# A change to a kernel

A Trainium2 kernel in Tile. Each change is traced through the code before it is run; then its result is given, and at the end why.

## The inputs

From the reference program:

~~~python
D_MODEL = 1024
BATCH = 1
SEQ = 256
DEPTH = 2
GRID_W = 64
CTX_LEN = 256
N_GROUPS = 4
GROUP_W = D_MODEL // 4
MIX_W = 4 * GROUP_W
SUB_W = GROUP_W // N_GROUPS
CHUNK = 128
POOL_WINDOWS = (2, 4, 8, 16)
MLA_HEADS = 4
QK_NOPE = 64
QK_ROPE = 32
V_HEAD = 64
QK_HEAD = QK_NOPE + QK_ROPE
Q_LORA = 3 * D_MODEL // 16
KV_LORA = D_MODEL // 8
ROPE_BASE = 10000.0
Q_BLOCK = 128
D_FF = 7 * D_MODEL // 2
N_EXPERTS = 8
TOP_K = 2
N_ADA = 6
EPS = 1e-6
N_DENSE = (DEPTH + 1) // 2
N_MOE = DEPTH // 2
OFF_A = 0
OFF_B = OFF_A + 2 * GROUP_W
OFF_CQ = OFF_B + GROUP_W
OFF_CKV = OFF_CQ + Q_LORA
OFF_CKR = OFF_CKV + KV_LORA
OFF_D = OFF_CKR + QK_ROPE
IN_W = OFF_D + GROUP_W
kernel_name = 'hybrid_parallel_groups_dit_block'
_drawn_inputs = setup_inputs
def setup_inputs(seed: int = 0) -> dict:
    key = jax.random.key(seed)
    ks = iter(jax.random.split(key, 40))
    def nrm(shape, scale):
        return jax.random.normal(next(ks), shape, jnp.float32) * scale
    def gain(shape, noise=0.02):
        return 1.0 + nrm(shape, noise)
    D = D_MODEL
    return {
        'x': nrm((BATCH, SEQ, D), 1.0),
        'c': nrm((BATCH, D), 1.0),
        'ctx': nrm((BATCH, CTX_LEN, D), 1.0),
        'c_ctx': nrm((D,), 1.0),
        'ada_w': nrm((DEPTH, D, N_ADA * D), 0.5 * D ** -0.5),
        'ada_b': nrm((DEPTH, N_ADA * D), 0.02),
        'norm1_g': gain((DEPTH, D)),
        'w_in': nrm((DEPTH, D, IN_W), D ** -0.5),
        'gmlp_norm_g': gain((DEPTH, GROUP_W)),
        'spatial_w': nrm((DEPTH, N_GROUPS, CHUNK, CHUNK), CHUNK ** -0.5),
        'spatial_b': gain((DEPTH, N_GROUPS, CHUNK)),
        'pool_w': nrm((DEPTH, N_GROUPS, SUB_W, SUB_W), SUB_W ** -0.5),
        'pool_scale': gain((DEPTH, GROUP_W), 0.1),
        'q_norm_g': gain((DEPTH, Q_LORA)),
        'w_uq': nrm((DEPTH, Q_LORA, MLA_HEADS * QK_HEAD), Q_LORA ** -0.5),
        'kv_norm_g': gain((DEPTH, KV_LORA)),
        'w_ukv': nrm((DEPTH, KV_LORA, MLA_HEADS * (QK_NOPE + V_HEAD)), KV_LORA ** -0.5),
        'qk_q_g': gain((DEPTH, QK_HEAD)),
        'qk_k_g': gain((DEPTH, QK_HEAD)),
        'fourier_w': nrm((DEPTH, GROUP_W, GROUP_W), GROUP_W ** -0.5),
        'w_out': nrm((DEPTH, MIX_W, D), MIX_W ** -0.5),
        'norm2_g': gain((DEPTH, D)),
        'ffn_w_gate': nrm((N_DENSE, D, D_FF), D ** -0.5),
        'ffn_w_up': nrm((N_DENSE, D, D_FF), D ** -0.5),
        'ffn_w_down': nrm((N_DENSE, D_FF, D), D_FF ** -0.5),
        'router_w': nrm((N_MOE, D, N_EXPERTS), D ** -0.5),
        'moe_w_gate': nrm((N_MOE, N_EXPERTS, D, D_FF), D ** -0.5),
        'moe_w_up': nrm((N_MOE, N_EXPERTS, D, D_FF), D ** -0.5),
        'moe_w_down': nrm((N_MOE, N_EXPERTS, D_FF, D), D_FF ** -0.5),
    }
def setup_inputs(seed=0):
    import zlib
    import numpy as np
    out = dict(_drawn_inputs(seed))
    spreads = {}
    factors = {'ctx': 5.045,
     'norm1_g': 4.306,
     'gmlp_norm_g': 8.0,
     'spatial_b': 8.0,
     'pool_scale': 2.672,
     'q_norm_g': 8.0,
     'kv_norm_g': 8.0,
     'qk_q_g': 8.0,
     'qk_k_g': 8.0,
     'norm2_g': 3.465}
    for name, (base, spread) in spreads.items():
        noise = np.random.default_rng([zlib.crc32(name.encode()), seed]).standard_normal(out[name].shape)
        drawn = base * np.exp(spread * noise) if base else spread * noise
        out[name] = jnp.asarray(drawn.astype(out[name].dtype))
    for name, factor in factors.items():
        out[name] = (out[name] * factor).astype(out[name].dtype)
    return out
~~~

## The kernel

This version passes the check below. Parts that the changes do not touch are left out, as marked.

~~~python
from contextlib import ExitStack
import numpy as np
import concourse.bass as bass
import concourse.bacc as bacc
import concourse.tile as tile
from concourse import mybir
from concourse.bass_utils import run_bass_kernel_spmd
F32 = mybir.dt.float32
F32R = mybir.dt.float32r
I32 = mybir.dt.int32
AF = mybir.ActivationFunctionType
ALU = mybir.AluOpType
AX = mybir.AxisListType
PSUM = bass.MemoryType.PSUM
D = 1024
T = 256
KT = 8
FF = 3584
NCH = 14
# ... lines 20 to 24 left out
for _n, _w in (("ident", 128), ("ones", 1), ("sel", 8), ("neghalf", 8), ("tri", 128), ("iota", 128), ("iota64", 128),
# ... lines 26 to 31 left out
for _n, _w in (("n1g", 8), ("n2g", 8), ("adab", 48), ("gmlp", 2), ("pscale", 2), ("qg", 2), ("kvg", 1)):
# ... lines 33 to 42 left out
def _consts():
# ... lines 44 to 46 left out
    put("ident", np.eye(128))
# ... lines 48 to 54 left out
    put("cs256", np.concatenate([np.cos(ang[:, 0::2]), np.sin(ang[:, 0::2]), np.cos(ang[:, 1::2]),
# ... lines 56 to 65 left out
    cosf = np.stack([cos, cos], axis=2).reshape(2, 128, 32)
    sinf = np.stack([-sin, sin], axis=2).reshape(2, 128, 32)
    put("cos", cosf.transpose(1, 0, 2).reshape(128, 64))
    put("sin", sinf.transpose(1, 0, 2).reshape(128, 64))
# ... lines 70 to 75 left out
    put("invc", ic.transpose(1, 0, 2).reshape(128, 512))
    e = np.arange(8)
    put("lt8", (e[None, :] < e[:, None]).astype(np.float32).reshape(1, 64))
    put("neghalf", -0.5)
    return c
def _pt(v):
    return v.reshape(-1, 128).T
def _layout(i):
    a = {}
    a["cst"] = _consts()
    a["cT"] = np.stack([_pt(i["c"][0]), _pt(i["c_ctx"])], axis=2).reshape(128, 16)
    tok = np.concatenate([i["x"][0], i["ctx"][0]], axis=0)
    a["xT"] = tok.reshape(2, 256, 8, 128).transpose(0, 3, 2, 1).reshape(2, 128, 2048)
    for l in range(2):
# ... lines 90 to 97 left out
        ps("adab", _pt(i["ada_b"][l]))
# ... lines 99 to 104 left out
        kv = i["w_ukv"][l].reshape(128, 4, 2, 64).transpose(0, 2, 1, 3).reshape(128, 512)
# ... lines 106 to 110 left out
        pb("ws", i["spatial_w"][l].transpose(2, 0, 1).reshape(128, 512))
        bs = np.repeat(i["spatial_b"][l].reshape(2, 2, 1, 128), 64, axis=2).reshape(2, 128, 128)
        pb("bs", bs.transpose(1, 0, 2).reshape(128, 256))
# ... lines 114 to 117 left out
        pb("wp", wp.reshape(128, 256))
        pb("wf", i["fourier_w"][l].reshape(2, 128, 256).transpose(1, 0, 2).reshape(128, 512))
        if l == 1:
            pb("rw", i["router_w"][0].reshape(8, 128, 8).transpose(1, 0, 2).reshape(128, 64))
# ... lines 122 to 126 left out
        cat = np.concatenate(cols, axis=1)
        wi = np.empty((5, 128, 2048), np.float32)
        cat = cat.reshape(8, 128, 5, 256)
        for u in range(5):
            c5 = cat[:, :, u]
            if u < 3:
                wi[u] = c5.reshape(8, 128, 2, 128).transpose(1, 2, 0, 3).reshape(128, 2048)
            else:
                wi[u] = c5.transpose(1, 0, 2).reshape(128, 2048)
        a[f"win{l}"] = wi
        a[f"wcq{l}"] = w[:, 768:896].reshape(8, 128, 128).transpose(1, 0, 2).reshape(128, 1024)
        w = i["w_out"][l]
        if l == 0:
            w = w.reshape(8, 128, 4, 2, 128).transpose(2, 1, 3, 0, 4)
# ... lines 141 to 147 stand in the diff
        o = np.empty((n, NCH, 3, 128, 2048), np.float32)
        if fm:
            for q, w in enumerate((g, u)):
                w = w.reshape(n, 8, 128, NCH, 2, 128).transpose(0, 3, 2, 4, 1, 5)
                o[:, :, q] = w.reshape(n, NCH, 128, 2048)
        else:
            w = np.stack([g, u]).reshape(2, n, 2, 4, 128, NCH, 256).transpose(1, 5, 2, 4, 3, 0, 6)
            o[:, :, :2] = w.reshape(n, NCH, 2, 128, 2048)
        o[:, :, 2] = d.reshape(n, NCH, 2, 128, 1024).transpose(0, 1, 3, 2, 4).reshape(n, NCH, 128, 2048)
        return o.reshape(n * NCH * 3, 128, 2048)
    a["ffn"] = units(i["ffn_w_gate"], i["ffn_w_up"], i["ffn_w_down"], True)
    a["moe"] = units(i["moe_w_gate"][0], i["moe_w_up"][0], i["moe_w_down"][0], False)
    return {k: np.ascontiguousarray(v, dtype=np.float32) for k, v in a.items()}
def build(tc, I, out):
    nc = tc.nc
    V, S, G, PE = nc.vector, nc.scalar, nc.gpsimd, nc.tensor
# ... lines 164 to 169 left out
    sm, sm_close = pool("sm", bufs=4, side="left")
    wps = []
    turns = {"raw": 0, "split": 0, "unit": 0}
    def weights(name, nraw, nw):
        wps.append((*pool(name, bufs=2, side="left"), nraw, nw))
# ... lines 175 to 184 left out
    def raw_unit(src, n=2048):
        turns["unit"] += 1
        i = turns["unit"] % (len(more) + sum(w[2] for w in wps))
        if i < len(more):
            r = more[i]()
            if isinstance(r, list):
                for k, h in enumerate(r):
                    nc.sync.dma_start(h, src[:, k * 1024:k * 1024 + 1024])
                return r
        else:
            wp, bufs = ring("raw")
            r = wp.tile([128, n], F32, tag="raw", bufs=bufs, name="raw")
        newest[:] = [nc.sync.dma_start(r, src).ins]
        return r
    def split(r):
        wp, bufs = ring("split")
        hi = wp.tile([128, 1024], F32R, tag="wh", bufs=bufs, name="wh")
        S.activation(hi, r, AF.Copy)
        lo = wp.tile([128, 1024], F32R, tag="wl", bufs=bufs, name="wl")
        V.tensor_tensor(out=lo, in0=r, in1=hi.bitcast(F32), op=ALU.subtract)
        return hi, lo
    def halves(src, n=2048):
        r = raw_unit(src, n)
        return [split(h) for h in (r if isinstance(r, list) else [r[:, a:a + 1024] for a in range(0, n, 1024)])]
    def mm3(o, wh, wl, rh, rl, start, stop, **kw):
        PE.matmul(o, wh, rh, start=start, stop=False, **kw)
        PE.matmul(o, wh, rl, start=False, stop=False, **kw)
        PE.matmul(o, wl, rh, start=False, stop=stop, **kw)
    def hilo(hi, lo, src):
        S.activation(hi, src, AF.Copy)
        V.tensor_tensor(out=lo, in0=src, in1=hi.bitcast(F32), op=ALU.subtract)
# ... lines 216 to 224 left out
    nc.sync.dma_start(cT, I["cT"])
    nc.sync.dma_start(cst[:, :early], I["cst"][:, :early])
    nc.sync.dma_start(prs[0], I["prs0"])
    def load_prb(l):
        prb[l] = per.tile([128, NPRB], F32, tag="prb", name=f"prb{l}")
        nc.sync.dma_start(prb[l], I[f"prb{l}"])
    def ps_(l, n, a=0, w=1):
        return prs[l][:, PRS[n][0] + a:PRS[n][0] + a + w]
    def pb_(l, n):
        return prb[l][:, PRB[n][0]:PRB[n][1]]
    ident = C("ident")
    ones = C("ones")
    ada = [per.tile([128, 48, 2], F32, name=f"ada{l}") for l in range(2)]
    c32 = per.tile([128, 8, 32], F32, name="c32")
    V.memset(c32, 0.0)
    S.activation(c32[:, :, 0:2], cT, AF.Silu)
    def adav(l, j, kt, s):
        return ada[l][:, j * 8 + kt, s:s + 1]
# ... lines 243 to 245 left out
    def temps(name, **bufs):
        nonlocal tp_close, tq_close
        if tp_close is not None:
            tp_close()
            tq_close()
        tq, tq_close = pool(name + "q", bufs=1, side="right")
        tm, tp_close = pool(name, bufs=1, side="right")
        NB.update(bufs)
        tp.update({k: tq if k in ("t1", "t2") else tm for k in bufs})
    def t8(name, dt=F32R, shape=(128, 8, 256)):
        return a8.tile(list(shape), dt, tag="a8", name=name)
    def tt(tag, name, shape, dt=F32):
        return tp[tag].tile(list(shape), dt, tag=tag, bufs=NB[tag], name=name)
    def t4(name, shape=(128, 4, 256)):
        return tt("t4", name, shape)
    def t3(name):
        return tt("t3", name, (128, 2, 4, 96))
    def t2(name, shape=(128, 2, 256), dt=F32):
        return tt("t2", name, shape, dt)
    def t1(name, shape=(128, 256)):
        return tt("t1", name, shape)
    def ta(name, shape=(128, 256)):
        return tt("ta", name, shape)
# ... lines 269 to 306 stand in the diff
        n = len(ss)
        ps = PS()
        for kt in range(8):
            j = kt % 4
            for i, s in enumerate(ss):
                sq = t1("sq")
                S.activation(sq, xs[s][:, kt], AF.Square)
                PE.matmul(ps[32 * j:32 * j + 32, i * 256:i * 256 + 256], ones.to_broadcast([128, 32]), sq, start=kt < 4 and i == 0,
                          stop=kt >= 4 and i == n - 1, tile_position=(0, 32 * j), skip_group_check=True)
        sb = t2("ssb", (128, 512))
        S.activation(sb[:, :n * 256], ps[:, :n * 256], AF.Copy)
        pt = PS()
        for t in range(2 * n):
            PE.matmul(pt[:, t:t + 1], sb[:, t * 128:t * 128 + 128], C("sel", 0, 1), start=True, stop=True)
        r = rstd(pt[:, :2 * n], 2 * n, D)
        R = []
        for i in range(n):
            pr = PS()
            for t in range(2):
                PE.transpose(pr[:, t * 128:t * 128 + 128], r[:, 2 * i + t:2 * i + t + 1].to_broadcast([128, 128]), ident)
            R.append(tt("R", "R", (128, 256)))
            S.activation(R[i], pr[:, :256], AF.Copy)
# ... lines 329 to 335 stand in the diff
            t_ = t1("nm")
            V.scalar_tensor_tensor(t_, xs[s][:, kt], g[:, i:i + 1], R, op0=ALU.mult, op1=ALU.mult)
            sh = adav(l, jsh, kt, s)
            S.activation(hi[:, kt], t_, AF.Identity, bias=sh)
            if lo is not None:
                V.scalar_tensor_tensor(lo[:, kt], t_, sh, hi[:, kt].bitcast(F32), op0=ALU.add, op1=ALU.subtract)
    ALL = list(range(8))
    def fm(w, xhl, n=256, kts=range(8), ps=None):
        ps = PW() if ps is None else ps
        last = len(xhl) - 1
        for kt in kts:
# ... lines 347 to 351 left out
    def tm(ws, xhl):
        pss = [PW() for _ in xhl]
# ... lines 354 to 365 left out
    def kv_in(l, st, ps_ckv, ps_g1, c0):
        st.ckvg = ta("ckvg")
        S.activation(st.ckvg, ps_ckv[:, c0:c0 + 256], AF.Copy, scale=ps_(l, "kvg"))
        sq = ta("ckvs")
        S.activation(sq, ps_ckv[:, c0:c0 + 256], AF.Square)
        st.g1 = ta("g1")
        V.tensor_copy(st.g1[64:96], ps_g1[64:96, c0:c0 + 256])
        ss = PS()
# ... lines 374 to 376 left out
        kp = PS()
        st.k = t3("k")
        for t in range(2):
            PE.transpose(kp[:, 32 * t:32 * t + 32], st.g1[64:96, t * 128:t * 128 + 128], ident[64:96, 64:96])
        for t in range(2):
            V.tensor_copy(st.k[:, t, :, 64:96], kp[:, None, 32 * t:32 * t + 32].to_broadcast([128, 4, 32]))
    def q_in1(l, st, ps_g1, c0):
        st.cq1s = ta("cq1s", (64, 256))
        S.activation(st.cq1s, ps_g1[:64, c0:c0 + 256], AF.Square)
        st.cq1g = ta("cq1g", (64, 256))
        V.tensor_scalar(st.cq1g, ps_g1[:64, c0:c0 + 256], ps_(l, "qg", 1)[:64], None, op0=ALU.mult)
    def q_in0(l, st, ps_cq, c0):
        sq = ta("cq0s")
        S.activation(sq, ps_cq[:, c0:c0 + 256], AF.Square)
        st.cq0g = ta("cq0g")
        S.activation(st.cq0g, ps_cq[:, c0:c0 + 256], AF.Copy, scale=ps_(l, "qg", 0))
        ss = PS()
# ... lines 394 to 397 left out
    def headnorm(z, g, rope):
        zf = z.rearrange("p t h d -> p (t h) d")
        sq = t3("hsq").rearrange("p t h d -> p (t h) d")
        S.activation(sq, zf, AF.Square)
        ss = sm.tile([128, 8], F32, tag="hss", name="hss")
        V.tensor_reduce(out=ss, in_=sq, axis=AX.X, op=ALU.add)
        r = rstd(ss, 8, 96)
        V.tensor_tensor(out=zf, in0=zf, in1=r[:, :, None].to_broadcast([128, 8, 96]), op=ALU.mult)
        V.tensor_tensor(out=zf, in0=zf, in1=g[:, None, :].to_broadcast([128, 8, 96]), op=ALU.mult)
        if rope:
            for t in range(2):
# ... lines 409 to 413 left out
                w = ta("rp", (128, 4, 32))
                w4 = w.rearrange("p h (a b f) -> p h a b f", a=2, b=2)
                for b in range(2):
                    V.tensor_tensor(out=w4[:, :, :, b, :], in0=z4[:, :, :, 1 - b, :],
                                    in1=s4[:, None, :, b, :].to_broadcast([128, 4, 2, 8]), op=ALU.mult)
                V.tensor_tensor(out=zr, in0=zr, in1=co[:, None, :].to_broadcast([128, 4, 32]), op=ALU.mult)
                V.tensor_tensor(out=zr, in0=zr, in1=w, op=ALU.add)
    def head_t(z, name, scale=1.0):
        dst = t4(name, (96, 4, 256))
        for h2 in range(2):
            ps = PS()
            pv = ps.rearrange("p (h t) -> p h t", h=2)
            for h in range(2):
                for t in range(2):
                    PE.transpose(pv[:96, h, t * 128:t * 128 + 128], z[:, t, 2 * h2 + h, :], ident)
            S.activation(dst[:, 2 * h2:2 * h2 + 2, :], pv[:96], AF.Copy, scale=scale)
        return dst
    def kv_up(l, st, rope):
        r, k = st.kr, st.k
        st.v = tt("v", "v", (128, 2, 256))
        for t in range(2):
            ps = PS()
            PE.matmul(ps, st.ckvg[:, t * 128:t * 128 + 128], pb_(l, "wukv"), start=True, stop=True)
            S.activation(k[:, t, :, :64], ps[:, :256].rearrange("p (h d) -> p h d", h=4), AF.Copy,
# ... lines 438 to 441 left out
    def q_up(l, st, rope):
        r = st.qr
        q = t3("q")
        for t in range(2):
            ps = PS()
            PE.matmul(ps[:, :384], st.cq0g[:, t * 128:t * 128 + 128], pb_(l, "wuq0"), start=True, stop=False)
            PE.matmul(ps[:, :384], st.cq1g[:, t * 128:t * 128 + 128], pb_(l, "wuq1")[:64], start=False, stop=True)
            S.activation(q[:, t].rearrange("p h d -> p (h d)"), ps[:, :384], AF.Copy, scale=r[:, t:t + 1])
        headnorm(q, pb_(l, "gq"), rope)
        st.qT = head_t(q, "qT", SCALE)
    def attend(st, keys):
        nk = 2 * len(keys)
        pts = {}
        def soft(h, t):
            sc = PSC()
            for i, ks in enumerate(keys):
                PE.matmul(sc[:, i * 256:i * 256 + 256], st.qT[:, h, t * 128:t * 128 + 128], ks.kT[:, h, :],
                          start=True, stop=True)
            m = sm.tile([128, 6], F32, tag="mx", bufs=6, name="mx")
            V.tensor_reduce(out=m[:, 0:1], in_=sc[:, :nk * 128], axis=AX.X, op=ALU.max, negate=True)
            p = tb("p")
            S.activation(p[:, :nk * 128], sc[:, :nk * 128], AF.Exp, bias=m[:, 0:1], accum_out=m[:, 1:2])
            V.reciprocal(m[:, 2:3], m[:, 1:2])
            V.tensor_scalar(p[:, :nk * 128], p[:, :nk * 128], m[:, 2:3], None, op0=ALU.mult)
            tr = PTR()
            for k in range(nk):
                PE.transpose(tr[:, k * 128:k * 128 + 128], p[:, k * 128:k * 128 + 128], ident)
            pts[h] = tb("pt", (128, 4, 128))
            S.activation(pts[h][:, :nk], tr.rearrange("p (k q) -> p k q", k=4)[:, :nk], AF.Copy)
        def soft2(pr, t):
            sc = PSC()
            for j in range(2):
                PE.matmul(sc[:, j * 256:j * 256 + 256], st.qT[:, 2 * pr + j, t * 128:t * 128 + 128],
                          keys[0].kT[:, 2 * pr + j, :], start=True, stop=True)
            m = sm.tile([128, 6], F32, tag="mx", bufs=6, name="mx")
            V.tensor_reduce(out=m[:, 0:2], in_=sc.rearrange("p (j k) -> p j k", j=2), axis=AX.X, op=ALU.max,
                            negate=True)
            p = tb("p")
            for j in range(2):
                a = slice(j * 256, j * 256 + 256)
                S.activation(p[:, a], sc[:, a], AF.Exp, bias=m[:, j:j + 1], accum_out=m[:, 2 + j:3 + j])
            V.reciprocal(m[:, 4:6], m[:, 2:4])
            p2 = p.rearrange("p (j k) -> p j k", j=2)
            V.tensor_tensor(out=p2, in0=p2, in1=m[:, 4:6, None].to_broadcast([128, 2, 256]), op=ALU.mult)
            tr = PTR()
            for k in range(4):
                PE.transpose(tr[:, k * 128:k * 128 + 128], p[:, k * 128:k * 128 + 128], ident)
            pt = tb("pt", (128, 4, 128))
            S.activation(pt.rearrange("p k q -> p (k q)"), tr, AF.Copy)
# ... lines 491 to 503 left out
        for pr in range(2):
            for t in range(2):
                if nk == 2:
                    steps.append(lambda pr=pr, t=t: (soft2(pr, t), mix(pr, t)))
                    continue
                steps.append(lambda pr=pr, t=t: soft(2 * pr, t))
                steps.append(lambda pr=pr, t=t: (soft(2 * pr + 1, t), mix(pr, t)))
# ... lines 511 to 527 left out
    def gate_mix(l, st):
        ss = sm.tile([128, 2], F32, tag="vss", name="vss")
        for t in range(2):
            S.activation(t1("vsq"), st.va[:, t], AF.Square, accum_out=ss[:, t:t + 1])
# ... lines 532 to 536 left out
        for b in range(2):
            ps = PS()
# ... lines 539 to 543 left out
            y = t1("ya", (128, 2, 128))
            V.scalar_tensor_tensor(y, ps[:, :256].rearrange("p (t c) -> p t c", t=2), ps_(l, "gmlp", b),
                                   bs[:, b, None, :].to_broadcast([128, 2, 128]), op0=ALU.mult, op1=ALU.add)
# ... lines 547 to 549 left out
    def pool_mix(l, st):
        z = st.z
        inv = C("invc").rearrange("p (b t) -> p b t", b=2)
        s2 = t2("s2", (128, 2, 272))
        s4 = t2("s4", (128, 2, 272))
        s8 = s2[:, 1]
        V.tensor_tensor(out=s2[:, :, 1:272], in0=z[:, :, 0:271], in1=z[:, :, 1:272], op=ALU.add)
        V.tensor_tensor(out=s4[:, :, 2:271], in0=s2[:, :, 1:270], in1=s2[:, :, 3:272], op=ALU.add)
        d = t2("df")
        V.tensor_tensor(out=d[:64, 0], in0=s2[:64, 0, 8:264], in1=inv[:64, 0], op=ALU.mult)
        V.tensor_tensor(out=d[64:, 0], in0=s4[64:, 0, 8:264], in1=inv[64:, 0], op=ALU.mult)
        V.tensor_tensor(out=s8[:, 4:269], in0=s4[:, 1, 2:267], in1=s4[:, 1, 6:271], op=ALU.add)
        V.tensor_tensor(out=d[64:, 1], in0=s8[64:, 4:260], in1=s8[64:, 12:268], op=ALU.add)
        V.tensor_tensor(out=d[64:, 1], in0=d[64:, 1], in1=inv[64:, 1], op=ALU.mult)
        V.tensor_tensor(out=d[:64, 1], in0=s8[:64, 8:264], in1=inv[:64, 1], op=ALU.mult)
        V.tensor_tensor(out=d, in0=d, in1=z[:, :, 8:264], op=ALU.subtract)
        wpl = pb_(l, "wp").rearrange("p (b d) -> p b d", b=2)
        for b in range(2):
            ps = PS()
            PE.matmul(ps[:, :256], wpl[:, b, :], d[:, b], start=True, stop=True)
            sc = ps_(l, "pscale", b)
            S.activation(st.mh[:, 2 + b], ps[:, :256], AF.Copy, scale=sc)
            V.scalar_tensor_tensor(st.ml[:, 2 + b], ps[:, :256], sc, st.mh[:, 2 + b].bitcast(F32), op0=ALU.mult,
                                   op1=ALU.subtract)
    def fourier_in(st, pz):
        zd = st.zd = t2("zd")
        z0 = t1("z0")
        S.activation(z0, pz[:, :256], AF.Copy)
        V.tensor_tensor(out=zd[:, 0], in0=z0, in1=pz[:, 256:], op=ALU.add)
        V.tensor_tensor(out=zd[:, 1], in0=z0, in1=pz[:, 256:], op=ALU.subtract)
    def fourier_mix(l, st):
        cs = C("cs256").rearrange("p (t f) -> p t f", t=2)
        y = t2("fy")
        for b in range(2):
            ps = PS()
            for t in range(2):
                PE.matmul(ps[:, t * 256:t * 256 + 256], st.zd[:, t, b * 128:b * 128 + 128], cs[:, t, :], start=True, stop=True)
            a = t2("fa", (128, 2, 128, 2))
            S.activation(a, ps.rearrange("p (r c j) -> p c j r", r=2, c=2), AF.Copy)
            p2 = PS()
# ... lines 590 to 593 left out
        for b in range(2):
            ps = PS()
# ... lines 596 to 598 left out
    def wout(l, s, st):
        def step(u):
            for m, w in enumerate(halves(I[f"wout{l}"][u])):
                d = 2 * u + m
                ps = PW()
# ... lines 604 to 607 left out
                V.scalar_tensor_tensor(x, ps[:, :256], adav(l, 2, d, s), x, op0=ALU.mult, op1=ALU.add)
        return [lambda u=u: step(u) for u in range(4)]
    KORD = [6, 7, 0, 1, 2, 3, 4, 5]
    def u_out(st, b, ps, c0):
        if b == 0:
            st.u = t2("u")
        S.activation(st.u[:, b], ps[:, c0:c0 + 256], AF.Gelu_apprx_tanh)
    def v_out(st, ps):
        st.va = t2("va")
        S.activation(st.va.rearrange("p t f -> p (t f)"), ps, AF.Gelu_apprx_tanh)
    def z_out(st, b, ps, c0):
        if b == 0:
            st.z = t2("z", (128, 2, 272))
            V.memset(st.z[:, :, 0:8], 0.0)
            V.memset(st.z[:, :, 264:272], 0.0)
        V.tensor_copy(st.z[:, b, 8:264], ps[:, c0:c0 + 256])
# ... lines 624 to 630 stand in the diff
    pq, pq_close = pool("pq0", bufs=1, space=PSUM)
    PB = lambda: pb.tile([128, 512], F32, tag="b", name="b")
    turn = [0]
    def PS():
        turn[0] += 1
        return PB() if turn[0] % 5 > 2 else pq.tile([128, 512], F32, tag="b0", bufs=3, name="b0")
    PSC = PTR = lambda: PS()
    PW = lambda: pq.tile([128, 512], F32, tag="w", bufs=3, name="w")
    x_, c_ = St(), St()
    for s in (0, 1):
        nc.sync.dma_start(xs[s], I["xT"][s])
    big = lambda: [t8("adaw", F32, (128, 2048))]
    adaw[0] = ada0_load(0, big())
    adaw[4] = ada0_load(4, big())
    rw0 = t8("rw0", F32, (128, 2048))
    nc.sync.dma_start(rw0, I["win0"][0])
    adaw[1] = ada0_load(1, [t4("adaw", (128, 1024)) for _ in range(2)])
    for u in (5, 2, 6):
        adaw[u] = ada0_load(u)
    adaw[3] = ada0_load(3, [t2("adaw", (128, 512)) for _ in range(4)])
    adaw[7] = ada0_load(7, [tt(k, "adaw", (128, 512)) for k in ("v", "v", "tb", "tb")])
    R = stats(0, 1)
    ada0_unit(0)
    ada0_unit(4)
    xhl = [(t8("xh0"), t8("xl0")), (t8("xh1"), t8("xl1"))]
    for a in range(4):
        if a:
            with tc.high_priority():
                ada0_unit(a)
                ada0_unit(4 + a)
        for s in (1, 0):
            modulate(0, "n1g", 0, 1, s, R[s], [2 * a, 2 * a + 1], *xhl[s])
        if a == 0:
            ws = [split(rw0[:, 0:1024]), split(rw0[:, 1024:2048])]
            pckv, pg1 = PW(), PW()
        fm(ws[0], xhl, kts=[2 * a, 2 * a + 1], ps=pckv)
        fm(ws[1], xhl, kts=[2 * a, 2 * a + 1], ps=pg1)
    nc.sync.dma_start(cst[:, early:], I["cst"][:, early:])
    load_prb(0)
    def w0_u():
        for b, w in enumerate(halves(I["win0"][1])):
# ... lines 672 to 674 left out
    def w0_v():
        pv = tm(halves(I["win0"][3]), xhl)
        v_out(x_, pv[0])
        v_out(c_, pv[1])
    def w0_z():
        pz = [fm(w, xhl) for w in halves(I["win0"][2])]
# ... lines 681 to 683 left out
    def w0_d():
        pd = tm(halves(I["win0"][4]), xhl)
        fourier_in(x_, pd[0])
        fourier_in(c_, pd[1])
    kv_in(0, c_, pckv, pg1, 256)
    kv_in(0, x_, pckv, pg1, 0)
    kv_up(0, c_, False)
    for st, c0 in ((x_, 0), (c_, 256)):
        q_in1(0, st, pg1, c0)
    pcq = fm(halves(I["wcq0"], 1024)[0], xhl)
    kv_up(0, x_, True)
# ... lines 695 to 703 stand in the diff
    new_mix(c_)
    w_ = wout(0, 0, x_)
    merge([lambda: fourier_mix(0, c_), w_[0], lambda: gate_mix(0, c_)] + w_[1:] + [lambda: pool_mix(0, c_)],
          attend(c_, [c_]))
    fhl = (t8("fh"), t8("fl"))
    modulate(0, "n2g", 3, 4, 0, stats(0), ALL, *fhl)
    for f in wout(0, 1, c_):
# ... lines 711 to 717 stand in the diff
        nc.sync.dma_start(r, src)
        return r
    nc.sync.dma_start(prs[1], I["prs1"])
# ... lines 721 to 745 stand in the diff
        def down(c, hh, hl):
            for m, wd in enumerate(halves(I["ffn"][3 * c + 2])):
                for d in range(8):
                    a = slice(d * 128, d * 128 + 128)
                    o = acc[d // 2][:, (d % 2) * 256:(d % 2) * 256 + 256]
                    last = c == NCH - 1 and m == 1
                    first = c == 0 and m == 0 and d % 2 == 0
                    mm3(o, wd[0][:, a], wd[1][:, a], hh[m], hl[m], first, last and d % 2 == 1,
                        skip_group_check=True)
        prev = None
        for c in range(NCH):
            for f in extra.get(c, []):
                f()
            rg = raw_unit(I["ffn"][3 * c])
            ru = raw_unit(I["ffn"][3 * c + 1])
            hh, hl = [], []
            for m in range(2):
# ... lines 763 to 771 left out
                hh.append(fp.tile([128, 256], F32R, tag="hh", bufs=3, name="hh"))
                hl.append(fp.tile([128, 256], F32R, tag="hl", bufs=3, name="hl"))
# ... lines 774 to 776 left out
            prev = (hh, hl)
        down(NCH - 1, *prev)
        for d in range(8):
            x = xs[s][:, d]
            V.scalar_tensor_tensor(x, acc[d // 2][:, (d % 2) * 256:(d % 2) * 256 + 256], adav(0, 5, d, s), x,
                                   op0=ALU.mult, op1=ALU.add)
    fc = []
    def norm2_c():
        fc.extend((t8("fh"), t8("fl")))
        modulate(0, "n2g", 3, 4, 1, stats(1), ALL, *fc)
    ex0 = {c: [] for c in range(NCH)}
# ... lines 788 to 794 stand in the diff
    load_prb(1)
    x1, c1 = St(), St()
    xhl = []
    def l1_norm():
        xhl.append((t8("xh"), t8("xl")))
        modulate(1, "n1g", 0, 1, 0, stats(0), ALL, *xhl[0])
    def l1_kv():
        new_mix(x1)
        ws = halves(I["win1"][0])
        pckv, pg1 = fm(ws[0], xhl), fm(ws[1], xhl)
# ... lines 805 to 807 left out
    def l1_q():
        pcq = fm(halves(I["wcq1"], 1024)[0], xhl)
        q_in0(1, x1, pcq, 0)
        q_up(1, x1, True)
    def l1_f():
        fourier_in(x1, tm(halves(I["win1"][4]), xhl)[0])
        fourier_mix(1, x1)
    def l1_u():
        for b, w in enumerate(halves(I["win1"][1])):
            u_out(x1, b, fm(w, xhl), 0)
    def l1_v():
        v_out(x1, tm(halves(I["win1"][3]), xhl)[0])
        gate_mix(1, x1)
    def l1_z():
        for b, w in enumerate(halves(I["win1"][2])):
# ... lines 823 to 825 left out
    for c, f in ((0, l1_norm), (3, l1_kv), (4, l1_q)):
        ex1[c].append(f)
    for u in range(8, 24):
        ex1[u - 10 if u > 11 else u - 8].append(lambda u=u: ada1_unit(u))
# ... lines 830 to 835 left out
    TB = lambda name, shape: te.tile(list(shape), F32, tag="tb", name=name)
# ... lines 837 to 840 left out
    def PS():
        turn[0] += 1
        return PSC() if turn[0] % 2 else PTR()
    chain = PS
# ... lines 845 to 849 left out
    PW = fill
    def filler(f):
        def run():
            nonlocal PS
            PS = fill
            f()
            PS = chain
        return run
    chl = [tuple(t8(n, F32R, (128, 8, 258)) for n in ("xh", "xl"))]
    ch, cl = chl[0]
    gc = sm.tile([128, 8], F32, tag="gc", bufs=1, name="gc")
    V.scalar_tensor_tensor(gc, ada[1][:, 8:16, 1], 1.0, ps_(1, "n1g", 0, 8), op0=ALU.add, op1=ALU.mult)
    hilo(ch[:, :, 256:258], cl[:, :, 256:258], ada[1][:, 0:8, 1:2].to_broadcast([128, 8, 2]))
    for kt in range(8):
        g = gc[:, kt:kt + 1]
        S.activation(ch[:, kt, :256], xs[1][:, kt], AF.Copy, scale=g)
# ... lines 866 to 869 left out
    ws = halves(I["win1"][0])
    PW = chain
    pg1, pckv = fm(ws[1], chl, 258), fm(ws[0], chl, 258)
    PW = fill
    cc = [t1("cc") for _ in range(2)]
    for b, (ps, a, z) in enumerate(((pckv, 0, 128), (pg1, 64, 96))):
        V.tensor_tensor(out=cc[b][a:z], in0=ps[a:z, :256], in1=Rc[a:z], op=ALU.mult)
        V.tensor_scalar(cc[b][a:z], cc[b][a:z], ps[a:z, 256:257], None, op0=ALU.add)
# ... lines 878 to 883 left out
    def wout1(u, m, kt):
        if not wacc:
            wacc.extend(pq.tile([128, 512], F32, tag=f"acc{i}", name=f"acc{i}") for i in range(4))
        if m == 0:
            wraw[u] = raw_unit(I["wout1"][u])
# ... lines 889 to 893 left out
    def masks(gm, slots, numbers="iota"):
# ... lines 895 to 898 left out
    g2 = sm.tile([128, 8], F32, tag="g2", bufs=1, name="g2")
    V.scalar_tensor_tensor(g2, ada[1][:, 32:40, 0], 1.0, ps_(1, "n2g", 0, 8), op0=ALU.add, op1=ALU.mult)
    rw = pb_(1, "rw").rearrange("p (k e) -> p k e", k=8)
    V.tensor_tensor(out=c32[:, :, 0:8], in0=rw, in1=g2[:, :, None].to_broadcast([128, 8, 8]), op=ALU.mult)
    ps = fill()
    for kt in range(8):
        PE.matmul(ps[:, 0:8], adav(1, 3, kt, 0).to_broadcast([128, 128]), rw[:, kt], start=kt == 0, stop=kt == 7)
    shl = sm.tile([128, 8], F32, tag="shl", bufs=1, name="shl")
    V.tensor_copy(shl, ps[:, 0:8])
    spares = [t8("spare", F32, (128, 2048)) for _ in range(NPRE)]
# ... lines 909 to 912 left out
    for i in range(NPRE + 1):
        first[i] = old() if i == 2 else spares[i - (i > 2)]
        nc.sync.dma_start(first[i], I["moe"][i])
# ... lines 916 to 919 left out
    PW = PS
# ... lines 921 to 924 left out
    hT = t8("hT", F32)
    NHT = 4
    ps = PS()
    for d in range(8):
        x = xs[0][:, d]
        xlast = V.scalar_tensor_tensor(x, wacc[d // 2][:, (d % 2) * 256:(d % 2) * 256 + 256], adav(1, 2, d, 0), x,
                                       op0=ALU.mult, op1=ALU.add).ins
        sq = t1("sq")
# ... lines 933 to 937 left out
        PE.matmul(o[:, :256], ones.to_broadcast([128, 32]), sq, start=d < 4, stop=False, tile_position=(0, 32 * j),
                  skip_group_check=True)
        PE.matmul(o[:, 256:], c32[:, d, :], x, start=False, stop=d >= 4, tile_position=(0, 32 * j),
                  skip_group_check=True)
    sb = t2("ssb", (128, 512))
    sbi = S.activation(sb, ps, AF.Copy).ins
    ps = PS()
    for t in range(2):
        PE.matmul(ps[:, t:t + 1], sb[:, t * 128:t * 128 + 128], C("sel", 0, 1), start=True, stop=True)
    R = rstd(ps[:, :2], 2, D)
    pt = PS()
    for t in range(2):
        PE.matmul(pt[:, t * 8:8 + t * 8], sb[:, 256 + t * 128:384 + t * 128], C("sel"), start=True, stop=True)
    with tc.issue_after(sbi):
        for d in range(NHT, 8):
            S.activation(hT[:, d], xs[0][:, d], AF.Copy, scale=g2[:, d:d + 1])
    rt = sm.tile([128, 2, 16], F32, bufs=1, name="rt")
    L = sm.tile([128, 2, 8], F32, tag="L", bufs=1, name="L")
    for t in range(2):
        V.scalar_tensor_tensor(L[:, t], pt[:, t * 8:8 + t * 8], R[:, t:t + 1], shl, op0=ALU.mult, op1=ALU.add)
    la = L[:, :, None, :].to_broadcast([128, 2, 8, 8])
    lb = L[:, :, :, None].to_broadcast([128, 2, 8, 8])
    gt = t1("gt", (128, 2, 8, 8))
    eq = t1("eq", (128, 2, 8, 8))
    V.tensor_tensor(out=gt, in0=la, in1=lb, op=ALU.is_gt)
    V.tensor_tensor(out=eq, in0=la, in1=lb, op=ALU.is_equal)
    lt8 = C("lt8").rearrange("p (e j) -> p e j", e=8)
    V.tensor_tensor(out=eq, in0=eq, in1=lt8[:, None].to_broadcast([128, 2, 8, 8]), op=ALU.mult)
    V.tensor_tensor(out=gt, in0=gt, in1=eq, op=ALU.add)
    gate, slot = rt[:, :, 0:8], rt[:, :, 8:16]
    sel = sm.tile([128, 2, 8], F32, tag="sel", bufs=1, name="sel")
    selr = sm.tile([128, 2, 8], F32, tag="selr", bufs=1, name="selr")
    V.tensor_reduce(out=sel, in_=gt, axis=AX.X, op=ALU.add)
    V.tensor_scalar(selr, sel, 1.5, None, op0=ALU.is_lt)
    pp = PS()
    PE.matmul(pp[:, 0:16], C("tri"), selr.rearrange("p t e -> p (t e)"), start=True, stop=False)
    PE.matmul(pp[:, 8:16], ones.to_broadcast([128, 128]), selr[:, 0], start=False, stop=True)
    V.tensor_scalar(slot, selr, -1e4, 1e4, op0=ALU.mult, op1=ALU.add)
    V.tensor_tensor(out=slot, in0=slot, in1=pp[:, :16].rearrange("p (t e) -> p t e", t=2), op=ALU.add)
    gm0 = t2("gm", (128, 2, 1, 128))
    last_mask = masks(gm0, [[slot[:, t, 0:1] for t in range(2)]])
    ht = t8("ht", F32, (128, 2, 1024))
    for t in range(2):
        for k4 in range(2):
            ps = fill()
            for k in range(4):
                PE.transpose(ps[:, k * 128:k * 128 + 128], hT[:, k4 * 4 + k, t * 128:t * 128 + 128], ident)
            a = slice(k4 * 512, k4 * 512 + 512)
            if k4:
                V.tensor_scalar(ht[:, t, a], ps, R[:, t:t + 1], None, op0=ALU.mult)
            else:
                S.activation(ht[:, t, a], ps, AF.Copy, scale=R[:, t:t + 1])
    NR = NE - 1
    cap = sm.tile([128, 8], F32, tag="cap", bufs=1, name="cap")
    slr = sm.tile([128, 4, NR], F32, tag="slr", bufs=1, name="slr")
    cnti = sm.tile([128, 2], I32, tag="cnti", bufs=1, name="cnti")
    ordi = sm.tile([128, NR], I32, tag="ordi", bufs=1, name="ordi")
    with tc.issue_after(last_mask):
        mxl = sm.tile([128, 2, 4], F32, tag="mxl", bufs=1, name="mxl")
        V.tensor_reduce(out=mxl[:, :, 0], in_=L, axis=AX.X, op=ALU.max)
        V.tensor_tensor(out=L, in0=L, in1=mxl[:, :, 0:1].to_broadcast([128, 2, 8]), op=ALU.subtract)
        S.activation(gate, L, AF.Exp)
        V.tensor_tensor(out=gate, in0=gate, in1=selr, op=ALU.mult)
        V.tensor_reduce(out=mxl[:, :, 1], in_=gate, axis=AX.X, op=ALU.add)
        V.reciprocal(mxl[:, :, 2], mxl[:, :, 1])
        V.tensor_tensor(out=gate, in0=gate, in1=mxl[:, :, 2:3].to_broadcast([128, 2, 8]), op=ALU.mult)
        cnt = sm.tile([128, 8], F32, tag="cnt", bufs=1, name="cnt")
        pp = PS()
        for t in range(2):
            PE.matmul(pp[:, 0:8], ones.to_broadcast([128, 128]), selr[:, t], start=t == 0, stop=t == 1)
        V.tensor_copy(cnt, pp[:, 0:8])
        r3 = [128, NR, NR]
        ca = cnt[:, None, 1:8].to_broadcast(r3)
        cb = cnt[:, 1:8, None].to_broadcast(r3)
        rg = t1("rg", tuple(r3))
        re_ = t1("rq", tuple(r3))
        V.tensor_tensor(out=rg, in0=ca, in1=cb, op=ALU.is_gt)
        V.tensor_tensor(out=re_, in0=ca, in1=cb, op=ALU.is_equal)
        V.tensor_tensor(out=re_, in0=re_, in1=lt8[:, 1:8, 1:8], op=ALU.mult)
        V.tensor_tensor(out=rg, in0=rg, in1=re_, op=ALU.add)
        rk = sm.tile([128, NR], F32, tag="rk", bufs=1, name="rk")
        V.tensor_reduce(out=rk, in_=rg, axis=AX.X, op=ALU.add)
        pm = t1("pm", tuple(r3))
        V.tensor_tensor(out=pm, in0=rk[:, None, :].to_broadcast(r3), in1=C("iota", 0, NR)[:, :, None].to_broadcast(r3),
                        op=ALU.is_equal)
        V.tensor_tensor(out=rg, in0=pm, in1=C("iota", 1, 8)[:, None, :].to_broadcast(r3), op=ALU.mult)
        V.tensor_reduce(out=rk, in_=rg, axis=AX.X, op=ALU.add)
        V.tensor_copy(ordi, rk)
        r4 = [128, 4, NR, NR]
        pg = t1("pg", tuple(r4))
        V.tensor_tensor(out=pg, in0=rt.rearrange("p t (a e) -> p (t a) e", a=2)[:, :, None, 1:8].to_broadcast(r4),
                        in1=pm[:, None].to_broadcast(r4), op=ALU.mult)
        V.tensor_reduce(out=slr, in_=pg, axis=AX.X, op=ALU.add)
        V.memset(cap[:, 0:1], 128.0)
        V.tensor_scalar(cap[:, 1:8], pm[:, 0], 64.0, 64.0, op0=ALU.mult, op1=ALU.add)
        V.tensor_tensor(out=cnt, in0=cnt, in1=cap, op=ALU.subtract)
        cmx = sm.tile([128, 2], F32, tag="cmx", bufs=1, name="cmx")
        V.tensor_reduce(out=cmx[:, 0:1], in_=cnt, axis=AX.X, op=ALU.max)
        V.tensor_scalar(cnti[:, 0:1], cmx[:, 0:1], 512.0, None, op0=ALU.add)
# ... lines 1037 to 1040 left out
    def PS():
        turn[0] += 1
        return pq.tile([128, 512], F32, tag="tr", bufs=2, name="b") if turn[0] % 2 else pq.tile([128, 512], F32, tag="b", name="b")
    def slots_of(st, gm, gates):
        st.gT = gp.tile([128, 256], F32R, tag="gT", name="gT")
        st.g = sm.tile([128, 1], F32, tag="sg", bufs=8, name="sg")
        ps = PS()
        for t in range(2):
            PE.transpose(ps[:, t * 128:t * 128 + 128], gm[t], ident)
        for t in range(2):
            PE.matmul(ps[:, 256:257], gm[t], gates[t], start=t == 0, stop=t == 1)
        S.activation(st.gT, ps[:, :256], AF.Copy)
# ... lines 1053 to 1057 left out
    def prep_full(slots, gates, gm=None):
        st = St()
        if gm is None:
            gm = t2("gm", (128, 2, 1, 128))
            masks(gm, [slots])
        gm = [gm[:, t, 0] for t in range(2)]
        e = t8("ef", F32R, (128, 2, 8, 128))
        for k4 in range(2):
            ps = PS()
            gather(gm, range(4 * k4, 4 * k4 + 4), ps, 128)
            for k in range(4):
                kt = 4 * k4 + k
                sh = adav(1, 3, kt, 0)
                S.activation(e[:, 0, kt], ps[:, k * 128:k * 128 + 128], AF.Identity, bias=sh)
                V.scalar_tensor_tensor(e[:, 1, kt], ps[:, k * 128:k * 128 + 128], sh, e[:, 0, kt].bitcast(F32), op0=ALU.add,
# ... lines 1073 to 1076 left out
    def prep_small(ranks):
        n = len(ranks)
        gm = t8("gms", F32, (128, 2, n, 128))
        masks(gm, [[slr[:, 2 * t + 1, r:r + 1] for t in range(2)] for r in ranks], "iota64")
        es = t8("es", F32, (128, 8, n, 64))
        for kt in range(8):
            ps = PS()
# ... lines 1084 to 1088 left out
        for i, r in enumerate(ranks):
# ... lines 1090 to 1092 left out
            sts.append(st)
# ... lines 1094 to 1096 left out
    def unit_at(e, u):
        if isinstance(e, int):
            return I["moe"][e * NCH * 3 + u]
        return I["moe"][bass.ds(e * (NCH * 3) + u, 1)].rearrange("a p f -> p (a f)")
    def split_unit(e, u):
        if isinstance(e, int) and e == 0 and u in first:
            r = first[u]
            ws = []
            for a in (0, 1024):
                nsplit[0] += 1
                with ExitStack() as st:
# ... lines 1108 to 1110 left out
                    ws.append(split(r[:, a:a + 1024]))
            return ws
        return halves(unit_at(e, u))
    def full(st, e):
        yd = []
        def down(c, g):
# ... lines 1117 to 1119 left out
            for m in range(2):
                PE.transpose(pt[:, m * 128:m * 128 + 128], g[:, m * 128:m * 128 + 128], ident)
            hhl = t2("hhl", (128, 2, 256), F32R)
# ... lines 1123 to 1130 left out
        def chunk(c):
# ... lines 1132 to 1139 left out
            g = t1("sg")
# ... lines 1141 to 1144 left out
            prev.append(g)
            if c == NCH - 1:
                down(c, prev.pop())
                st.y = t8("y", F32R, (128, 2, 1024))
                for q in range(2):
                    a = slice(q * 512, q * 512 + 512)
                    S.activation(st.y[:, 0, a], yd[q], AF.Copy, scale=st.g)
# ... lines 1152 to 1155 left out
    def add_to(d, ps):
        x = xs[0][:, d]
        V.scalar_tensor_tensor(x, ps, adav(1, 5, d, 0), x, op0=ALU.mult, op1=ALU.add)
    def scatter_full(st):
        for d2 in range(4):
            ps = PS()
# ... lines 1162 to 1168 left out
    def small(st, e, last=False):
        yd = []
        def down(c, g):
            if not yd:
                yd.append(pq.tile([128, 512], F32, tag="ys", name="ys"))
            pt = pq.tile([128, 512], F32, tag="tr", bufs=2, name="tr")
            for m in range(2):
                PE.transpose(pt[:, m * 64:m * 64 + 64], g[64:, m * 128:m * 128 + 128], ident[64:, 64:])
            h = t1("hs", (128, 128))
            V.tensor_copy(h, pt[:, :128])
            r = raw_unit(unit_at(e, c * 3 + 2))
            rs = r if isinstance(r, list) else [r[:, 0:1024], r[:, 1024:2048]]
            for m in range(2):
                for q in range(2):
                    PE.matmul(yd[0][64 * q:64 * q + 64, :], h[:, m * 64:m * 64 + 64], rs[m][:, q * 512:q * 512 + 512],
                              start=c == 0 and m == 0, stop=c == NCH - 1 and m == 1, tile_position=(0, 64 * q))
        prev = []
        def chunk(c):
            ps = pq.tile([128, 512], F32, tag="gu", bufs=2, name="gu")
            for hf in range(2):
                r = raw_unit(unit_at(e, c * 3 + hf))
                rs = r if isinstance(r, list) else [r[:, 0:1024], r[:, 1024:2048]]
                for k in range(4):
                    kt = 4 * hf + k
                    for q in range(2):
                        a = (k % 2) * 512 + q * 256
                        PE.matmul(ps[64 * q:64 * q + 64, :256], st.e[:, kt], rs[k // 2][:, a:a + 256], start=kt == 0,
                                  stop=kt == 7, tile_position=(0, 64 * q))
            g = t1("sg")
# ... lines 1198 to 1201 left out
            prev.append(g)
            if c == NCH - 1:
                down(c, prev.pop())
                y = t2("ys", (128, 512))
                S.activation(y, yd[0], AF.Copy, scale=st.g)
                scatter_small(st, y)
        def scatter_small(st, y):
            gT = st.gT.bitcast(F32)
            for d2 in range(2):
                pss = [PS(), PS()]
# ... lines 1212 to 1278 left out
def kernel(**inputs):
# ... lines 1280 to 1282 left out
    I = {}
    for k, a in arrays.items():
        I[k] = nc.dram_tensor(f"in_{k}", a.shape, F32, kind="ExternalInput").ap()
# ... lines 1286 to 1291 left out
~~~

## The check

Each version is built for the chip and then run in the instruction-level simulator with its race detector on. The run must end, and the outputs must be finite and agree with the reference within bounds. A version can fail by a data race, a semaphore race, a deadlock, NaN or inf, wrong values, a read of memory that it has not written, or a refusal by the build. The simulator fills memory that was never written with NaN and refuses most reads of bytes that still belong to an earlier tile. Tile gives a tile its slot at its first write; tiles of one tag take their slots in the order in which the code first writes them, while other ready work may be reordered; a deadlock over slots is found when the kernel is built.

## Change 1, to the kernel above

~~~diff
--- before.py
+++ after.py
@@ -141,7 +141,9 @@
         else:
             w = w.reshape(4, 2, 128, 1024)[[3, 0, 1, 2]].transpose(0, 2, 1, 3)
         a[f"wout{l}"] = w.reshape(4, 128, 2048)
-    a["ada0"] = i["ada_w"][0].reshape(8, 128, 24, 256).transpose(2, 1, 0, 3).reshape(24, 128, 2048)
+    a["ada0"] = np.concatenate(
+        [i["ada_w"][0][:, :2048].reshape(8, 128, 8, 256).transpose(2, 1, 0, 3).reshape(8, 128, 2048),
+         i["ada_w"][0][:, 2048:].T.reshape(16, 2, 128, 1024).transpose(0, 2, 1, 3).reshape(16, 128, 2048)])
     a["ada1"] = i["ada_w"][1].T.reshape(24, 2, 128, 1024).transpose(0, 2, 1, 3).reshape(24, 128, 2048)
     def units(g, u, d, fm):
         n = g.shape[0]
@@ -269,38 +271,42 @@
     def tb(name, shape=(128, 512)):
         return TB(name, shape)
     adaw = {}
-    aw = None
     def ada0_load(u, tiles=None):
         if tiles is None:
-            if u < 20:
-                tiles = [raw_unit(I["ada0"][u])] if u < 8 or u % 2 else [aw]
-            else:
-                tiles = [ada_raw(I["ada0"][u])]
-            load = u > 7 and u < 20 and u % 2 == 0
+            tiles = [raw_unit(I["ada0"][u])]
         else:
-            load = True
-        n = 2048 // len(tiles)
-        if load:
+            n = 2048 // len(tiles)
             for i, t in enumerate(tiles):
                 nc.sync.dma_start(t, I["ada0"][u][:, i * n:i * n + n])
+        n = 2048 // len(tiles)
         return [t[:, a:a + 256] for t in tiles for a in range(0, n, 256)]
     def ada0_unit(u):
-        r = adaw[u] if u in adaw else ada0_load(u)
-        ps = PS() if u < 8 else PW()
+        r = adaw[u]
+        ps = PS()
         for kt in range(8):
             j = kt % 4
             PE.matmul(ps[32 * j:32 * j + 32, :256], c32[:, kt, :], r[kt],
                       start=kt < 4, stop=kt >= 4, tile_position=(0, 32 * j))
-        sb = (ta if u < 8 else t1)("adasb")
+        sb = ta("adasb")
         S.activation(sb, ps[:, :256], AF.Copy)
         for m in range(2):
             PE.matmul(ps[:, 256 + 2 * m:258 + 2 * m], sb[:, m * 128:m * 128 + 128], C("sel", 0, 2), start=True, stop=True)
         V.tensor_tensor(out=ada[0][:, 2 * u:2 * u + 2, :], in0=ps[:, 256:260].rearrange("p (m i) -> p m i", m=2),
                         in1=ps_(0, "adab", 2 * u, 2)[:, :, None].to_broadcast([128, 2, 2]), op=ALU.add)
+    def ada_cols(l, u, src, n):
+        r = src.rearrange("p (m k) -> p m k", m=2)
+        e = V if l == 0 else V
+        for m in range(2):
+            for i in range(n):
+                j = r[:, m] if i == n - 1 else tt("jk", "junk", (128, 1024))
+                e.scalar_tensor_tensor(j, r[:, m], 1.0, cb[0][:, i], op0=ALU.mult, op1=ALU.mult,
+                                       accum_out=ada[l][:, 2 * u + m, i:i + 1])
+        a = ada[l][:, 2 * u:2 * u + 2, :n]
+        e.tensor_tensor(out=a, in0=a, in1=ps_(l, "adab", 2 * u, 2)[:, :, None].to_broadcast([128, 2, n]), op=ALU.add)
     def rstd(ss, n, dim):
         ms = sm.tile([128, 8], F32, tag="ms", name="ms")
         V.tensor_scalar(ms[:, :n], ss, 1.0 / dim, EPS, op0=ALU.mult, op1=ALU.add)
-        r = sm.tile([128, 8], F32, tag="rs", bufs=12, name="rs")
+        r = sm.tile([128, 8], F32, tag="rs", bufs=8, name="rs")
         G.tensor_tensor(out=r[:, :n], in0=ms[:, :n], in1=C("neghalf", 0, n), op=ALU.pow)
         return r
     def stats(*ss):
@@ -329,7 +335,7 @@
         return R if n > 1 else R[0]
     def modulate(l, n, jsh, jsc, s, R, kts, hi, lo=None):
         a, w = kts[0], len(kts)
-        g = sm.tile([128, 8], F32, tag="gs", bufs=6, name="gs")
+        g = sm.tile([128, 8], F32, tag="gs", bufs=2, name="gs")
         V.scalar_tensor_tensor(g[:, :w], ada[l][:, jsc * 8 + a:jsc * 8 + a + w, s], 1.0, ps_(l, n, a, w), op0=ALU.add,
                                op1=ALU.mult)
         for i, kt in enumerate(kts):
@@ -624,7 +630,7 @@
     def new_mix(st):
         st.mh, st.ml = t8("mh"), t8("ml")
     NPRE = 3
-    temps("tp0", t4=3, t3=3, t2=8, t1=4, ta=6, tb=3, v=2, R=2)
+    temps("tp0", jk=1, t4=3, t3=3, t2=8, t1=3, ta=6, tb=3, v=2, R=2)
     TB = lambda name, shape: tt("tb", name, shape)
     weights("w0", 3, 3)
     pb, pb_close = pool("pb", bufs=2, space=PSUM)
@@ -695,9 +701,19 @@
     q_in0(0, x_, pcq, 0)
     q_in0(0, c_, pcq, 256)
     q_up(0, x_, True)
-    aw = t8("aw", F32, (128, 2048))
+    cb = []
+    def cast_c():
+        cb[:] = [t8("cb", F32, (128, 2, 1024))]
+        for i in range(2):
+            for k4 in range(2):
+                ps = PS()
+                for k in range(4):
+                    PE.transpose(ps[:, k * 128:k * 128 + 128],
+                                 c32[:, k4 * 4 + k, i:i + 1].to_broadcast([128, 128]), ident)
+                S.activation(cb[0][:, i, k4 * 512:k4 * 512 + 512], ps, AF.Copy)
+    cast_c()
     new_mix(x_)
-    ada0s = lambda *us: lambda: [ada0_unit(u) for u in us]
+    ada0s = lambda *us: lambda: [ada_cols(0, u, raw_unit(I["ada0"][u]), 2) for u in us]
     merge(pri(1000, attend(x_, [x_, c_])),
           [ada0s(8, 9), w0_v, w0_u, ada0s(10, 11), lambda: gate_mix(0, x_), w0_z, w0_d, lambda: fourier_mix(0, x_),
            ada0s(12, 13), ada0s(16, 17, 18, 19), lambda: q_up(0, c_, False), ada0s(14, 15), lambda: pool_mix(0, x_)])
@@ -711,7 +727,7 @@
         f()
     PS = PB
     pq_close()
-    temps("tp1", t4=3, t3=2, t2=6, t1=3, ta=5, v=2, R=1)
+    temps("tp1", jk=1, t4=2, t3=2, t2=6, t1=3, ta=5, v=2, R=1)
     rx, rx_close = pool("rx", bufs=1, side="left")
     def ada_raw(src):
         r = rx.tile([128, 2048], F32, tag="rx", bufs=1, name="rx")
@@ -721,25 +737,8 @@
     pq, pq_close = pool("pq1", bufs=1, space=PSUM)
     PW = lambda: pq.tile([128, 512], F32, tag="gu", bufs=2, name="gu")
     fp, fp_close = pool("fp", bufs=2, side="right")
-    cb = t8("cb", F32, (128, 2, 1024))
-    def cast_c():
-        for i in range(2):
-            for k4 in range(2):
-                ps = PS()
-                for k in range(4):
-                    PE.transpose(ps[:, k * 128:k * 128 + 128],
-                                 c32[:, k4 * 4 + k, i:i + 1].to_broadcast([128, 128]), ident)
-                S.activation(cb[:, i, k4 * 512:k4 * 512 + 512], ps, AF.Copy)
     def ada1_unit(u):
-        r = (raw_unit if u > 14 else ada_raw)(I["ada1"][u]).rearrange("p (m k) -> p m k", m=2)
-        n = 2 if u < 8 else 1
-        for m in range(2):
-            for i in range(n):
-                j = r[:, m] if n == 1 else t4("junk", (128, 1024))
-                V.scalar_tensor_tensor(j, r[:, m], 1.0, cb[:, i], op0=ALU.mult, op1=ALU.mult,
-                                       accum_out=ada[1][:, 2 * u + m, i:i + 1])
-        a = ada[1][:, 2 * u:2 * u + 2, :n]
-        V.tensor_tensor(out=a, in0=a, in1=ps_(1, "adab", 2 * u, 2)[:, :, None].to_broadcast([128, 2, n]), op=ALU.add)
+        ada_cols(1, u, (raw_unit if u > 14 else ada_raw)(I["ada1"][u]), 2 if u < 8 else 1)
     def ffn(s, fhl, extra):
         fh, fl = fhl
         acc = [pq.tile([128, 512], F32, tag=f"acc{i}", name=f"acc{i}") for i in range(4)]
@@ -788,7 +787,7 @@
     ex0[1] += pri(100, [norm2_c])
     ex0[0].append(cast_c)
     for u in range(4):
-        ex0[3 + u].append(lambda u=u: ada0_unit(20 + u))
+        ex0[3 + u].append(lambda u=u: ada_cols(0, 20 + u, ada_raw(I["ada0"][20 + u]), 2))
     for u in range(8):
         ex0[3 + u].append(lambda u=u: ada1_unit(u))
     ffn(0, fhl, ex0)
~~~

### Trace

1. Hunks in order.
 - `_layout`: `a["ada0"]` units 8..23 become column-major like `ada1`; units 0..7 keep the old layout.
 - `ada0_load`/`ada0_unit`: lose the `aw`, `PW` and `ada_raw` paths. New `ada_cols` uses V, tag `jk`, `cb[0]` and `ada[l]`.
 - `rstd`: tag `rs` 12 to 8. `modulate`: tag `gs` 6 to 2.
 - `tp0`: adds `jk=1`, `t1` 4 to 3.
 - Tile `aw` is replaced by `cb`, filled early by `cast_c()`; `ada0s` calls `ada_cols`.
 - `tp1`: adds `jk=1`, `t4` 3 to 2. The old `cb` and `cast_c` are removed and `ada1_unit` calls `ada_cols`.
 - `ex0[3+u]`: `ada_cols(0, 20+u, ada_raw(...), 2)`.

2. Layout. `[:, :2048].reshape(8,128,8,256).transpose(2,1,0,3)` gives unit, partition, kt, column, which is the old unit 0..7. `[:, 2048:].T` is (4096,1024); `reshape(16,2,128,1024).transpose(0,2,1,3)` gives unit, p, m, k. Unit u=8 holds outputs 2048 + m*128 + p, and `ada[0][:, 16+m]` is index 2048/128 + m. Unit 23 ends at column 47, the last of 48. The concatenation is 24 x 128 x 2048, so the indices agree.

3. Are all of units 0..7 in `adaw` now that `r = adaw[u]` has no fallback? The preload fills 0, 4, 1, then 5, 2, 6, then 3 and 7. The code calls 0, 4 and then, in the loop, a, 4+a for a=1..3. Every key exists. With `tiles` given, n is computed before the DMA loop and recomputed equal. Closed.

4. `ada_cols` arithmetic. For n=2, m=0: i=0 writes the product to junk [128,1024] and its sum to `ada[...,0]`; i=1 writes over `r[:, 0]` in place, after i=0 has read it. Then m=1 does the same on `r[:, 1]`. Each output element lies exactly over its own in0 element, and the Trainium skill gives two-tensor VectorE operations no two-port mode, so the split halves that make overlaps unsafe do not arise. All operands are fp32 SBUF starting at partition 0. The bias add follows the accumulator outputs through tracked accesses to `ada`. Legal and correct.

5. Who writes `cb[0]` before its first read? `cast_c()` runs before the merge. `c32[:, kt, i:i+1].to_broadcast([128,128])` transposed puts c[kt*128+n] at column n of every partition; four kt fill a 512-column bank, and two k4 fill 1024. `c32` holds Silu values in columns 0:2 until its rewrite from `rw`, after both ffns. `cast_c` assigns through `cb[:]`, so no local is bound. The later `cb = cnt[:, 1:8, None]...` is reached after the last `ada1_unit`. In the ffn phase, `ex0[0]` runs `cast_c` at c=0 and the first `ada_cols` comes at c=3. Closed.

6. Slots of tag `a8`. The first `cb` stands where `aw` stood and dies after `ada0s(14, 15)`, which also held the last even unit, 14, of `aw`. Beside it live four xh/xl tiles and `mh`, `ml`. The second `cb` is first written in `ex0[0]`, as before. No additional simultaneous `a8` tile is needed.

7. Could the new `PS()` calls starve PSUM? `cast_c` takes four turns. Each tile has four transposes and one ScalarE copy, then is free. The later parity `turn[0] % 2` does not shift, as `turn` is set to `[0]` again first. In the tp0 phase only the choice between tags `b` and `b0` shifts, by four modulo five, and the printed bodies hold at most two at once. Closed for the printed bodies.

8. `rs` at 8. From the start: stats 1; `kv_in` c 2, x 3; `kv_up` c 4; `kv_up` x 5; `q_in0` x 6, c 7; `q_up` x 8. Tile 9 takes 1's slot. Tile 7, `c_.qr`, lives until `q_up(0, c_)`, long before a fifteenth is asked for. Enough.

9. `gs` at 2. The first norm writes eight `g` in order; g number 3 waits for the readers of number 1, VectorE operations that come earlier in the code and need only `nm` slots and inputs already emitted: `xs`, `R` and ada columns. No cycle. Tag `t1` at 3 in tp0: `sq`, `nm`, `vsq`, `ya` and `z0` are each short-lived, and `adasb` uses `ta`. The printed users fit.

10. Space. In tp0: +4096 for `jk`, -1024 for `t1`, and -256 from `rs` and `gs`, so +2816 bytes. In tp1: +4096 for `jk` and -4096 for `t4`. The total for tp0 cannot be formed, since pool and constant sizes are left out.

11. Tag `t4` in tp1 with two slots. Who uses it? Junk no longer does. `head_t` does: `dst = t4(name, (96, 4, 256))`, for `st.qT` in `q_up` and for the keys' `kT`. Layer 1's x1 goes through `l1_kv` and `l1_q` during the second ffn, so `x1.kT` and `x1.qT` are made in tp1. Two slots are then full.

12. Does a third live `t4` exist? The context of layer 1 is projected after the ffn: `chl`, then `fm(ws[1], chl, 258)`, `cc`, and a state `c1` declared beside `x1`. It supplies keys and values to x1's attention, as `attend(x_, [x_, c_])` does in layer 0. tp1's `v=2` fits one `v` each for x1 and c1. In `soft`, `for i, ks in enumerate(keys)` reads `st.qT` with every `ks.kT`, so `x1.qT`, `x1.kT` and `c1.kT` must all live at the first score tile and until the last head.

13. Could `x1.kT` or `x1.qT` be freed first? Their last readers are the matmuls of `soft`, which come after `c1.kT` is written, since each head needs both key sets. Could a new `temps` give a fresh `t4` pool between? `temps` closes the old pools, which hold x1's `qT` and `kT`, still unread. The printed code after the ffn opens `te` for tag `tb` only. Most of lines 830 to 849, and lines 878 to 883 with the call that forms `c1.kT`, are left out; `head_t` is the only printed maker of such a tile, and it takes `t4`.

14. The same question for tp0: `t4=3` holds c_'s kT, x_'s kT and x_'s qT. c_'s qT is a fourth, but it waits only for a release by attention that needs nothing from it. That count of three matches layer 1's need, and the old `t4=3` in tp1 met it because junk was finished before `l1_kv`. With two, the first write of `c1.kT` waits for a release by readers that wait for `c1.kT`.

15. Remaining: `ada_cols(0, 20+u, ada_raw...)` keeps the order of tag `rx`, and columns 40..47 are complete before `adav(0, 5, ...)` at the ffn's end.

16. Weighing. The arithmetic, layout, `cb` lifetime and smaller rings hold. The `t4` cut leaves two slots for three tiles that attention in layer 1 reads together; that cycle is independent of the schedule and would be found at build. The left-out lines that place `c1.kT` keep it from being certain, and space in tp0 is a lesser risk. Forecast: a deadlock over slots of tag `t4`.

Verdict before the run: it deadlocks (chance of passing: 27 in 100).

### Result

The version deadlocked.

~~~text
DeadlockException: Deadlock detected!
Tile kT_8584 (needed by I-8590, InstActivation from kernel.py::435) is waiting for a slot of tag 't4' of pool 'tp1' (bufs=2); all of that tag's slots are held by kT_6001, qT_6287.
Tile s_8908 (needed by I-8909, InstMatmult from kernel.py::464) is waiting for a slot of tag 's' (without tag= or offset=, a tile's tag is its name) of pool 'pq2' (bufs=2); all of that tag's slots are held by s_8591, s_8858.
Tile wh_9477 (needed by I-9478, InstActivation from kernel.py::204) is waiting for a slot of tag 'wh' (without tag= or offset=, a tile's tag is its name) of pool 'w0' (bufs=3); all of that tag's slots are held by wh_9183, wh_9238, wh_9473.
If the tiles on a line above must be live at the same time, raise bufs= for their tag or give some of them another tag.
  line 1286, in kernel: with tile.TileContext(nc, schedule_with_timeline_sim=True) as tc:
~~~

## Trying a fix

Steps 11 to 14 found this. `kT_8584`, line 435, wants tag `t4` of pool `tp1` (bufs=2), held by `kT_6001` and `qT_6287`. Waits on `s_8908` (line 464) and `wh_9477` likely follow from it. Three slots are needed; junk can share them earlier, sparing `jk` in `tp1`.

~~~diff
--- before.py
+++ after.py
@@ -299,5 +299,5 @@
         for m in range(2):
             for i in range(n):
-                j = r[:, m] if i == n - 1 else tt("jk", "junk", (128, 1024))
+                j = r[:, m] if i == n - 1 else tt("jk" if l == 0 and u < 20 else "t4", "junk", (128, 1024))
                 e.scalar_tensor_tensor(j, r[:, m], 1.0, cb[0][:, i], op0=ALU.mult, op1=ALU.mult,
                                        accum_out=ada[l][:, 2 * u + m, i:i + 1])
@@ -728,5 +728,5 @@
     PS = PB
     pq_close()
-    temps("tp1", jk=1, t4=2, t3=2, t2=6, t1=3, ta=5, v=2, R=1)
+    temps("tp1", t4=3, t3=2, t2=6, t1=3, ta=5, v=2, R=1)
     rx, rx_close = pool("rx", bufs=1, side="left")
     def ada_raw(src):
~~~

Tag `t4` again has three slots in `tp1`, one for each tile that layer 1's attention reads together. Junk for units 20 to 23 and for `ada1` units 0 to 7 is finished before `l1_kv` asks for a slot. `tp1` keeps the size of the passing kernel, so only `tp0`, 2816 bytes larger before padding, carries a space risk. The smaller `gs` and `rs` rings remain a lesser risk, since later users are partly left out. Chance of passing: 85 in 100.

The patched version passed the check.

The run confirms that three `t4` slots in `tp1` end the deadlock, and that the `tp0` space and the smaller `gs` and `rs` rings pass as patched, with no run testing any of them alone; nothing was run on a chip. The patch cures the fault for the check. It gives up the separate `jk` tag in `tp1`, where junk shares `t4` again. The 2816 bytes named before the run are a net figure: the `tp0` pools grow by 3072 bytes, and the `rs` and `gs` rings, which lie in the pool `sm`, shrink by 256. That `c1.kT` is the third tile remains a reading of left-out lines.

## Why change 1 failed

A tile gets its slot at its first write and keeps it until its last use, so a tag needs at least as many slots as it has tiles that must be live at the same time. The rule comes from the stated Tile behaviour, and the message shows the wait. Before the change `t4=3` in `tp1` protected these lines: junk used the same three slots, but was finished before `l1_kv`.

On a chip. The build stops while the instructions are being ordered, so no program exists and nothing reaches a chip.

The trace in hindsight. Steps 11 to 14 decided it and hold. The placing of `c1.kT` rested on left-out lines, as step 16 says; the message settles that a third tile named `kT` is first written in `tp1` under `t4`.

The patched version keeps `rs` at 8, `gs` at 2 and `t1` at 3 in `tp0`, together with `jk=1` there, and passed. So these rings and the space in `tp0`, which step 10 left open, suffice in that version.

To carry over. When a change lowers the slot count of a shared tag because one user has moved away, count the remaining users' tiles that a single later step reads together, here `x1`'s queries and keys and, likely, the context's keys.
